# A change to a kernel

A Trainium2 kernel in raw Bass. Each change is traced through the code before it is run; then its result is given, and at the end why.

## The inputs

From the reference program:

~~~python
D_MODEL = 1024
BATCH = 1
SEQ = 256
DEPTH = 2
DEC_BATCH = 8
DEC_SEQ = 16
PAST_LEN = 256
CHUNK = 64
N_HEADS = 16
HEAD_DIM = D_MODEL // N_HEADS
D_FF = 2816
CONV_K = 31
N_A = DEPTH // 2
N_B = DEPTH - N_A
N_SUB = 3
ALPHA = float((2 * DEPTH) ** 0.25)
BETA = float((8 * DEPTH) ** -0.25)
Q_BLOCK = 128
LN_EPS = 1e-5
kernel_name = 'yoco_conformer_fox_stream_step'
_drawn_inputs = setup_inputs
def setup_inputs(seed: int = 0) -> dict:
    key = jax.random.key(seed)
    ks = jax.random.split(key, 40)
    n = lambda i, shape, s: jax.random.normal(ks[i], shape, jnp.float32) * s
    D = D_MODEL
    return {
        'x_prompt': n(0, (BATCH, SEQ, D), 1.0),
        'x_sample': n(1, (DEC_BATCH, DEC_SEQ, D), 1.0),
        'cache_conv': n(2, (N_A, DEC_BATCH, CONV_K - 1, D), 0.5),
        'cache_k': n(3, (DEC_BATCH, PAST_LEN, N_HEADS, HEAD_DIM), 1.0),
        'cache_v': n(4, (DEC_BATCH, PAST_LEN, N_HEADS, HEAD_DIM), BETA),
        'cache_logf': jax.nn.log_sigmoid(3.0 + n(5, (DEC_BATCH, PAST_LEN, N_HEADS), 1.0)),
        'c_prompt': n(6, (BATCH, D), 1.0),
        'c_sample': n(7, (DEC_BATCH, D), 1.0),
        'w_ada': n(8, (DEPTH, D, N_SUB * 3 * D), 0.1 * D ** -0.5),
        'b_ada': n(9, (DEPTH, N_SUB * 3 * D), 0.01),
        'ln_g': 1.0 + n(10, (DEPTH, N_SUB, D), 0.01),
        'ln_b': n(11, (DEPTH, N_SUB, D), 0.01),
        'ffn_w_gate': n(12, (DEPTH, 2, D, D_FF), D ** -0.5),
        'ffn_w_up': n(13, (DEPTH, 2, D, D_FF), D ** -0.5),
        'ffn_w_down': n(14, (DEPTH, 2, D_FF, D), BETA * D_FF ** -0.5),
        'pw1_w': n(15, (N_A, D, 2 * D), D ** -0.5),
        'pw1_b': n(16, (N_A, 2 * D), 0.01),
        'dw_w': n(17, (N_A, CONV_K, D), CONV_K ** -0.5),
        'dw_b': n(18, (N_A, D), 0.01),
        'conv_ln_g': 1.0 + n(19, (N_A, D), 0.01),
        'conv_ln_b': n(20, (N_A, D), 0.01),
        'pw2_w': n(21, (N_A, D, D), BETA * D ** -0.5),
        'pw2_b': n(22, (N_A, D), 0.01),
        'w_ada_kv': n(23, (D, 2 * D), 0.1 * D ** -0.5),
        'b_ada_kv': n(24, (2 * D,), 0.01),
        'w_k': n(25, (D, D), D ** -0.5),
        'w_v': n(26, (D, D), BETA * D ** -0.5),
        'w_f': n(27, (D, N_HEADS), D ** -0.5),
        'b_f': jnp.linspace(1.0, 6.0, N_HEADS, dtype=jnp.float32) + n(28, (N_HEADS,), 0.01),
        'w_q': n(29, (N_B, D, D), D ** -0.5),
        'w_o': n(30, (N_B, D, D), BETA * D ** -0.5),
    }
def setup_inputs(seed=0):
    import zlib
    import numpy as np
    out = dict(_drawn_inputs(seed))
    spreads = {}
    factors = {'cache_logf': 8.0,
     'b_ada': 3.721,
     'pw1_b': 5.351,
     'dw_b': 8.0,
     'conv_ln_g': 8.0,
     'conv_ln_b': 8.0,
     'pw2_b': 7.823,
     'b_ada_kv': 3.964}
    for name, (base, spread) in spreads.items():
        noise = np.random.default_rng([zlib.crc32(name.encode()), seed]).standard_normal(out[name].shape)
        drawn = base * np.exp(spread * noise) if base else spread * noise
        out[name] = __import__('jax').numpy.asarray(drawn.astype(out[name].dtype))
    for name, factor in factors.items():
        out[name] = (out[name] * factor).astype(out[name].dtype)
    return out
~~~

## The kernel

This version passes the check below. Parts that the changes do not touch are left out, as marked.

~~~python
from contextlib import ExitStack
import numpy as np
import concourse.bass as bass
from concourse import mybir
F32 = mybir.dt.float32
F32R = mybir.dt.float32r
ALU = mybir.AluOpType
ACT = mybir.ActivationFunctionType
AX = mybir.AxisListType
P = 128
D = 1024
KT = D // P
SEQ = 256
DB, DS = 8, 16
T = SEQ + DB * DS
FF = 2816
FT = FF // P
PAST = 256
# ... lines 19 to 26 stand in the diff
NG = 1 + DB
ALPHA = float(4 ** 0.25)
EPS = 1e-5
UNIT = 1024
RING = 4
NB32 = T // 32
# ... lines 33 to 35 left out
FFN_UNITS = 2 * FT + 3 * KT
NK = PAST + DS
# ... lines 38 to 54 left out
def _par(name, n):
    PAR[name] = (PAR["_end"][1], n)
    PAR["_end"] = (0, PAR["_end"][1] + n)
PAR["_end"] = (0, 0)
_par("ln_g", 7 * KT)
_par("ln_b", 7 * KT)
_par("cln_g", KT)
_par("cln_b", KT)
_par("b_ada", KT * N_VEC)
# ... lines 64 to 70 stand in the diff
PARTS = tuple((k, 1) for k in range(D // P))
C_ID, C_ONES, C_SELH, C_MP, C_MS, C_HEAD = 0, 128, 256, 512, 640, 656
N_CONST = 664
R_SELH, R_MP, R_MS, R_HEAD = (P + c - C_SELH for c in (C_SELH, C_MP, C_MS, C_HEAD))
N_ROUND = P + N_CONST - C_SELH
NCUM, NCS = DB * NK + SEQ, DB * NK
# ... lines 77 to 80 left out
AT = {job: n for n, job in enumerate(JOBS)}
# ... lines 82 to 86 left out
PLACES = (6 * [LOOP4] + [GAP_A, GAP_B, GAP_E] + [RAW4] + [GAP_A, GAP_B, GAP_C] + [GAP_D, GAP_F, GAP_E]
          + 6 * [LOOP4] + [GAP_A, GAP_B, GAP_E] + 6 * [LOOP4] + [GAP_A, GAP_B, GAP_E] + [GAP_D, GAP_F])
assert len(PLACES) == BLOCKS
# ... lines 90 to 92 left out
        for kq, place in enumerate(places):
# ... lines 94 to 97 left out
PIECE_USES = _piece_uses()
def build_program(nc, W, ADA0, ADA, par_d, con_d, x_d, c_d, conv_d, cw_d, kt_d, v_d, lf_d, wf_d,
                  y_o, kT_o, v_o, lf_o, conv_o, nc_d):
    with ExitStack() as ctx:
        place = [(nc.sbuf_base + 31) // 32 * 32]
        def at(name, shape, offset, dt=F32):
            return nc.alloc_sbuf_tensor_at(name, shape, dt, offset=offset)
        def sb(name, shape, dt=F32):
            n = int(np.prod(shape[1:])) * 4
            o = place[0]
            place[0] += (n + 31) // 32 * 32
            return at(name, shape, o, dt)
        def sem(name):
            return ctx.enter_context(nc.semaphore(name))
# ... lines 112 to 115 left out
        raw = sb("raw", [P, RING, UNIT])
        wH = sb("wH", [P, RING, UNIT], F32R)
        wL = sb("wL", [P, RING, UNIT], F32R)
        araw = sb("araw", [P, 2, 2, 512])
        hid = place[0]
        hidH = sb("hidH", [P, FT, T], F32R)
        hidL = sb("hidL", [P, FT, T], F32R)
        BLK = KT * T * 4
# ... lines 124 to 137 stand in the diff
        kF = at("kF", [P, KT, T], hid + 3 * BLK)
        vS = at("vS", [P, 3, D], hid + 4 * BLK)
        hH_off = hH.manual_sbuf_range[0]
        lfA = at("lfA", [H, NCUM], hH_off)
        lfS = lfA[:, 0:DB * NK].rearrange("h (b n) -> h b n", b=DB)
        lfP = lfA[:, DB * NK:NCUM]
        hL_off = hL.manual_sbuf_range[0]
        piece_at = {"raw": araw, "H": at("gapH", [P, 3, 2, 512], hH_off), "L": at("gapL", [P, 3, 2, 512], hL_off),
                    "Z": at("gapZ", [P, 2, 2, 512], z.manual_sbuf_range[0] + 4096),
                    "D": at("gapD", [P, 6, 2, 512], hid), "E": at("gapE", [P, 4, 2, 512], hid + 4 * BLK)}
# ... lines 148 to 152 left out
        q32 = at("q32", [P, KT, T], hid)
        KA = at("KA", [P, KT, SEQ], hid + 12288)
        VA = at("VA", [P, 2, D], hid + 20480)
        qP = at("qP", [P, 2, 2, SEQ], hid + 28672)
        Kn = at("Kn", [P, KT, DB * DS], araw.manual_sbuf_range[0])
        KTb = at("KTb", [P, 2, KT, PAST], hid + 32768)
# ... lines 159 to 180 left out
        tmp = sb("tmp", [P, 2, T])
        epS = sb("epS", [P, 2, DB * DS])
        zs = sb("zs", [P, T])
        rstd = sb("rstd", [P, T])
        mS = sb("mS", [P, T])
        vC = sb("vC", [P, 3, NB32])
        cS = sb("cS", [P, T])
# ... lines 188 to 194 left out
        mT = at("mT", [P, NB32, 32], zs.manual_sbuf_range[0])
        vT = at("vT", [P, NB32, 32], sqb.manual_sbuf_range[0])
        ncR = at("ncR", [P, NCS + 2 * SEQ], zs.manual_sbuf_range[0])
        ncA = at("ncA", [P, NCS + 2 * SEQ], zs.manual_sbuf_range[0], F32R)
        ncX, ncXL = at("ncX", [P, NCX], sqs.manual_sbuf_range[0]), at("ncXL", [P, NCX], rstd.manual_sbuf_range[0])
        ncXH = at("ncXH", [P, NCX], mS.manual_sbuf_range[0], F32R)
# ... lines 201 to 207 stand in the diff
               at("prS3", [P, 512], sg_off + 4 * NK + 2048)]
        assert sg_off + 4 * NK + 4096 <= epS.manual_sbuf_range[0]
        assert place[0] <= nc.sbuf_usable_end, place[0] - nc.sbuf_usable_end
        gap_c = [at(f"gapC{i}", [P, 2, 512], offset) for i, offset in enumerate(
            (tmp.manual_sbuf_range[0], hid + 4 * KT * UW, o4 + 32 * UW, o4 + 32 * UW + 4096))]
        assert tmp.manual_sbuf_range[0] + 4096 <= zs.manual_sbuf_range[0]
        z0R = at("z0R", [P, T], cS.manual_sbuf_range[0], F32R)
        wfR = at("wfR", [P, KT, 3, H], hid + 65536, F32R)
# ... lines 216 to 218 left out
        bank = [ctx.enter_context(nc.psum_tensor(f"bank{i}", [P, 512], F32)) for i in range(8)]
        MEAN, VAR, ADB = bank[6], bank[4], bank[7]
        def pcol(name, c=0, n=1):
            a = PAR[name][0]
            return par[:, bass.ds(a + c, n)]
        par_in, wf_in, con_in, x_in, c_in, convc_in, lf_in, conv_out = (sem(n) for n in (
            "par_in", "wf_in", "con_in", "x_in", "c_in", "convc_in", "lf_in", "conv_out"))
        land_in = [sem(f"land_in{i}") for i in range(FIRST_CHUNKS)]
        w_in = [sem(f"w_in{i}") for i in range(RING)]
        w_hi = sem("w_hi")
        w_lo = sem("w_lo")
        w_used = sem("w_used")
        piece_in = {p: sem(f"{p}_in") for p in ("raw0", "raw1", "Z0", "Z1", *GAP_B, *GAP_C, *GAP_E, *GAP_F, "H0", "H1", "D0", "D1")}
        a0_mm, a0_tv, a0_mod = (sem(n) for n in ("a0_mm", "a0_tv", "a0_mod"))
        a_mm, a_tv, a_mod = (sem(n) for n in ("a_mm", "a_tv", "a_mod"))
        cact_ok, init_dve, init_pool = sem("cact_ok"), sem("init_dve"), sem("init_pool")
        z_ready = sem("z_ready")
        c_mm, cs_done, xc_done, xcp_done, y0_done, z0_round = (sem(n) for n in (
            "c_mm", "cs_done", "xc_done", "xcp_done", "y0_done", "z0_round"))
        sq_done, sqs_done, ys_done, mean_ok, var_ok = (sem(n) for n in (
            "sq_done", "sqs_done", "ys_done", "mean_ok", "var_ok"))
        ms_done, sd_done = sem("ms_done"), sem("sd_done")
        vr_done, rs_done, zc_done, zn_done = (sem(n) for n in (
            "vr_done", "rs_done", "zc_done", "zn_done"))
        mt_done, vt_done, m2_done, rc_done = (sem(n) for n in ("mt_done", "vt_done", "m2_done", "rc_done"))
        ab0_done, ab_done, hp_done, hs1_done, hs_done, hh_done, hl_done, xa_done = (sem(n) for n in (
            "ab0_done", "ab_done", "hp_done", "hs1_done", "hs_done", "hh_done", "hl_done", "xa_done"))
        sm_done, bp_done = sem("sm_done"), sem("bp_done")
        gm_done = sem("gm_done")
        ep1_done = sem("ep1_done")
# ... lines 249 to 257 stand in the diff
        kv_out, nc_out, fin_out = sem("kv_out"), sem("nc_out"), sem("fin_out")
        nch_done, ncl_done, conr_done, ncp_in, ncs_in, ncr_done, ncx_in, ncx_out = (sem(n) for n in (
            "nch_done", "ncl_done", "conr_done", "ncp_in", "ncs_in", "ncr_done", "ncx_in", "ncx_out"))
        q_done, qp_done, qbd_done, nc_zero, vn_zero = (sem(n) for n in (
            "q_done", "qp_done", "qbd_done", "nc_zero", "vn_zero"))
        ka_in, va_in, kn_in = sem("ka_in"), sem("va_in"), sem("kn_in")
        sk_in, sv_in = ([sem(f"{n}{i}") for i in range(2)] for n in ("sk_in", "sv_in"))
        turn_mm, turned = sem("turn_mm"), sem("turned")
# ... lines 266 to 272 stand in the diff
        LAST_MEANS, LAST_BANKS = 3, (0, 1, 2, 3, 7)
        VECTOR_STREAMS = 1
        FIRST_STREAMS = {0: 1, 2: 2, 3: 3, 4: 5, 5: 6}
        M_S0, M_S1, M_PW2, M_S2, M_KV, M_S3, M_S4, M_O, M_S5 = range(9)
        FFN_M = [M_S0, M_S2, M_S3, M_S5]
# ... lines 278 to 286 left out
        B_CONV, B_CONV_GAP, B_PW2_GAP, B_O_GAP = 9, (10, 11, 12), (13, 14, 15), (34, 35)
        def streams(ap):
            return ap.rearrange("p k (b t) -> p k b t", b=DB)
# ... lines 290 to 293 left out
        def window(ap, q):
            return (ap[:, q:q + SEQ],
                    ap[:, HIST + SEQ:UROW].rearrange("p (b t) -> p b t", b=DB)[:, :, q:q + DS])
# ... lines 297 to 300 left out
        def over_tokens(ap, k):
            return ap.unsqueeze(3).to_broadcast([P, k, DB, DS])
        def piece_tile(place):
            if place in GAP_C:
                return gap_c[int(place[-1])][:]
            return piece_at[place[:-1]][:, int(place[-1])]
# ... lines 307 to 311 left out
            if d % 4 < 3:
                return u4[:, d % 4, g]
            return (u4_own[:], u4_tail[:, 0], u4_tail[:, 1], u4_low[:])[g]
        def shifted_rows(queue, d, t):
            for g in range(4):
# ... lines 317 to 327 stand in the diff
            def w_unit(n, slot, wait=True):
                if wait:
                    sp.wait_ge(w_lo, n - (RING - 1))
                sp.dma_start(raw[:, slot, :], W[n]).then_inc(w_in[slot], 16)
            def w_units(n, count, wait=True):
                for j in range(count):
                    w_unit(n + j, j % RING, wait)
            def piece(s, kq):
                place, before = PLACES[s][kq], PIECE_USES[4 * s + kq][1]
                if before is not None and place in LOOP4:
                    sp.wait_ge(a_mm, eaten(before))
                sp.dma_start(piece_tile(place), ADA[4 * s + kq]).then_inc(piece_in[place], 16)
# ... lines 340 to 342 left out
            def ffn(fi):
# ... lines 344 to 353 left out
                if n_up:
                    w_units(u + 2 * RING, RING)
                    for kq in range(4):
                        w_unit(u + 3 * RING + kq, kq)
                        if kq == 2:
                            mi, e = Z_FREE[fi]
                            sp.wait_ge(hp_done, KT * mi + KT)
                            sp.wait_ge(xa_done, KT * e + KT)
# ... lines 362 to 393 left out
            for p, c in enumerate(FIRST):
# ... lines 395 to 403 left out
            sp.wait_ge(mean_ok, 1)
            sp.dma_start(conv_in[:], conv_d).then_inc(convc_in, 16)
            def conv_tile(d):
                sp.wait_ge(u_done, 2 + d + 1)
                if d > 3:
# ... lines 409 to 420 stand in the diff
                w_units(U_PW1 + RING + RING * i, RING)
                for d in (2 * i - 1, 2 * i):
                    if d >= 0:
                        conv_tile(d)
                if i == 2:
                    piece(B_CONV, 2)
                    piece(B_CONV, 3)
                elif i == 3:
# ... lines 429 to 434 left out
            sp.wait_ge(cv_mm, KT - 2)
            piece(B_CONV_GAP[2], 0)
            sp.wait_ge(cv_mm, KT - 1)
# ... lines 438 to 440 left out
            sp.wait_ge(convst_ok, 1)
            sp.dma_start(conv_o[:, 0:KT - 1], conv_st[:]).then_inc(conv_out, 16)
            sp.dma_start(conv_o[:, KT - 1], conv_end[:]).then_inc(conv_out, 16)
# ... lines 444 to 471 left out
            def new_v(b):
                sp.dma_start(Vn[P - DS:P, b % 2], v_o[SEQ + DS * b:SEQ + DS * b + DS, :]).then_inc(sv_in[b % 2], 16)
# ... lines 474 to 513 left out
        def _(pool):
            g = nc.gpsimd
            def center(n, q):
                pool.wait_ge(cs_done, n + 1)
                if q == 2:
                    pool.wait_ge(xa_done, KT * (n + (n == 0)))
                if q == 0:
                    g.tensor_tensor(z[:, 0, :], z[:, 0, :], cS[:], ALU.subtract).then_inc(y0_done, 1)
                else:
                    ks = slice(2 * q, 2 * q + 2)
                    g.tensor_tensor(xa[:, ks, :], xa[:, ks, :], cS[:].unsqueeze(1).to_broadcast([P, 2, T]),
                                    ALU.subtract).then_inc(xcp_done, 1)
            def add_tile(n, k):
                pool.wait_ge(z_ready, 2 + KT * n + k + 1)
                with_first = n in ROUNDED
                if k == 1 and with_first:
                    pool.wait_ge(y0_done, n + 1)
                    g.tensor_tensor(zs[:], z[:, 0, :], z[:, 1, :], ALU.add).then_inc(ys_done, 1)
                elif k == 2 and not with_first:
                    g.tensor_tensor(zs[:], z[:, 1, :], z[:, 2, :], ALU.add).then_inc(ys_done, 1)
                elif k > 1:
                    pool.wait_ge(ys_done, tiles_before(n) + k - 2 + with_first)
                    g.tensor_tensor(zs[:], zs[:], z[:, k, :], ALU.add).then_inc(ys_done, 1)
            def add_square(n, k):
                pool.wait_ge(sq_done, KT * n + k + 1)
                if k == 1:
                    g.tensor_tensor(sqs[:], sqb[:, 0], sqb[:, 1], ALU.add).then_inc(sqs_done, 1)
                else:
                    pool.wait_ge(sqs_done, sums_before(n) + n + k - 1)
                    g.tensor_tensor(sqs[:], sqs[:], sqb[:, k % 2], ALU.add).then_inc(sqs_done, 1)
# ... lines 544 to 549 left out
            def modulate(mi):
# ... lines 551 to 554 left out
                for k0, nk in PARTS if mi else START_PARTS:
# ... lines 556 to 565 left out
                    g.tensor_tensor(dd, streams(z[:, ks, SEQ:T]),
                                    over_tokens(Am[:, mi % 2, ks, 1:NG], nk), ALU.mult).then_inc(hs1_done, nk)
# ... lines 568 to 570 left out
            def residual(e):
                for k in range(KT):
                    c, first = e * KT + k, 0
                    if e == 1:
                        first = SEQ
                        g.tensor_scalar(xa[:, k, 0:SEQ], z[:, k, 0:SEQ], gA[:, c:c + 1], bP[:, k:k + 1],
                                        ALU.mult, ALU.add)
                    g.tensor_scalar(xa[:, k, first:T], z[:, k, first:T], gA[:, c:c + 1], bA[:, c:c + 1],
                                    ALU.mult, ALU.add).then_inc(xa_done, 1)
# ... lines 580 to 584 left out
            pool.wait_ge(convc_in, 16)
            g.memset(uF[:, :, 0:HIST], 0.0).then_inc(hist_ok, 1)
            g.memset(uF[:, :, UROW:UW], 0.0).then_inc(hist_ok, 1)
            for k in range(KT):
                op = g.tensor_copy(uF[:, k, HIST + SEQ:UROW].rearrange("p (b t) -> p b t", b=DB)[:, :, 0:HIST],
                                   conv_in[:, k])
# ... lines 591 to 610 stand in the diff
            sums(3)
            modulate(3)
            pool.wait_ge(f_mm, 1)
            pool.wait_ge(hl_done, 8 * M_KV + 8)
            modulate(4)
            residual(3)
# ... lines 617 to 619 left out
            def block_q(b):
                for hh in range(2):
                    rows = slice(HD * hh, HD * hh + HD)
                    g.tensor_copy(qbd[rows, b % 2, :, DS * hh:DS * hh + DS],
                                  q32[rows, :, SEQ + DS * b:SEQ + DS * b + DS]).then_inc(qbd_done, 1)
# ... lines 625 to 634 left out
            pool.wait_ge(xa_done, 5 * KT)
# ... lines 636 to 652 left out
        def _(act):
# ... lines 654 to 661 left out
            def shift(n):
                if n in ROUNDED:
                    act.wait_ge(z_ready, 2 + KT * n + 1)
                    a.activation(z0R[:], z[:, 0, :], ACT.Copy).then_inc(z0_round, 1)
                act.wait_ge(c_mm, n + 1)
                a.activation(cS[:], MEAN[:, 0:T], ACT.Copy, scale=float(KT)).then_inc(cs_done, 1)
            def square(n, k):
                if k == 0:
                    act.wait_ge(y0_done, n + 1)
                else:
                    act.wait_ge(z_ready, 2 + KT * n + k + 1)
# ... lines 673 to 677 left out
            def mean_square(n, following=None):
                act.wait_ge(mt_done, n + 1)
                a.activation(mS[:], MEAN[:, 0:T], ACT.Copy).then_inc(ms_done, 1)
                if n == 6:
                    a.activation(cS[:], MEAN[:, 0:T], ACT.Copy, scale=-1.0).then_inc(ms_done, 1)
# ... lines 683 to 686 left out
            def split_h(m, mi, src, dst):
# ... lines 688 to 691 left out
                for k0, nk in PARTS if mi else START_PARTS:
# ... lines 693 to 705 left out
                    a.activation(dst[:, k0:k0 + nk, :], src[:, k0:k0 + nk, :], ACT.Copy).then_inc(hh_done, nk)
# ... lines 707 to 709 left out
            def ffn(fi):
                u = FFN_U[fi]
                def gate_up(i):
                    for j in range(2):
                        f, n = 2 * i + j, u + 4 * i + 2 * j
                        act.wait_ge(w_used, n + 1)
                        act.wait_ge(prod, FT * fi + f + 1)
# ... lines 717 to 719 left out
                        act.wait_ge(prod, FT * fi + f + 3)
                        a.activation(hidH[:, f, :], tmp[:, j, :], ACT.Copy).then_inc(hidh, 1)
# ... lines 722 to 749 left out
            for d in range(KT):
                j, n = d % 2, U_PW1 + 2 * d
                if d == 4:
                    shift(1)
                refill(n + RING, 2 * j)
                act.wait_ge(w_used, n + 2)
                act.wait_ge(u_done, d + 1)
                a.activation(sg[:, j, :], bank[2 * j + 1][:, 0:T], ACT.Sigmoid,
                             bias=pcol("pw1_b", KT + d)).then_inc(sig_done, 1)
                refill(n + RING + 1, 2 * j + 1)
                act.wait_ge(u_done, 2 + d + 1)
# ... lines 761 to 769 stand in the diff
            square(1, KT - 4)
            square(1, KT - 3)
            square(1, KT - 2)
            square(1, KT - 1)
            a.preload_act_table(ACT.Sqrt)
            mean_square(1, ACT.Silu)
            act.wait_ge(a_mm, last_in("H", B_CONV_GAP))
            for k0, nk in PARTS:
                act.wait_ge(zn_done, KT * 1 + k0 + nk)
                for k in range(k0, k0 + nk):
                    a.activation(h32[:, k, :], z[:, k, :], ACT.Silu, bias=pcol("cln_b", k),
                                 scale=pcol("cln_g", k)).then_inc(silu_done, 1)
                act.wait_ge(silu_done, k0 + nk)
# ... lines 783 to 801 left out
            a.activation(wfR[:, :, 0:2, :], wf[:].unsqueeze(2).to_broadcast([P, KT, 2, H]), ACT.Copy).then_inc(wf_hi, 1)
# ... lines 803 to 869 left out
            act.wait_ge(turned, DB)
# ... lines 871 to 884 left out
        def _(dve):
# ... lines 886 to 895 left out
            def modulation(s, bank=ADB):
                dve.wait_ge(a_mm, 4 * s + 6)
                dve.wait_ge(a_mod, s + 1)
                v.transpose(adaT[:].rearrange("p m c -> p (m c)"), bank[:, 0:P]).then_inc(a_tv, 1)
                dve.wait_ge(a_tv, s + 2)
                k = 2 * FIRST_CHUNKS + 4 * s
                v.tensor_tensor(mods[:, bass.ds(k, 4), :], adaT[:, :, 0:NG],
                                pcol("b_ada", k, 4).unsqueeze(2).to_broadcast([P, 4, NG]), ALU.add).then_inc(a_mod, 1)
            def first_modulation(p):
# ... lines 905 to 911 left out
                v.tensor_tensor(mods[:, k:k + 2, :], adaT[:, 0:2, 0:NG],
                                pcol("b_ada", k, 2).unsqueeze(2).to_broadcast([P, 2, NG]), ALU.add).then_inc(a0_mod, 1)
            def center(n, k0, nk):
                dve.wait_ge(cs_done, n + 1)
                v.tensor_tensor(xa[:, k0:k0 + nk, :], xa[:, k0:k0 + nk, :],
                                cS[:].unsqueeze(1).to_broadcast([P, nk, T]), ALU.subtract).then_inc(xc_done, 1)
            def normalise(n, h=None, gap=(), second=bank[5]):
# ... lines 919 to 923 left out
                def scaled(k0, nk):
                    ks = slice(k0, k0 + nk)
                    dve.wait_ge(zc_done, KT * n + k0 + nk)
                    v.tensor_tensor(z[:, ks, :], z[:, ks, :],
                                    rstd[:].unsqueeze(1).to_broadcast([P, nk, T]), ALU.mult).then_inc(zn_done, nk)
# ... lines 929 to 931 left out
                v.tensor_tensor(vC[:, 0], mT[:, :, 0], mT[:, :, 0], ALU.mult).then_inc(m2_done, 1)
# ... lines 933 to 936 left out
                v.tensor_tensor(vC[:, 1], vT[:, :, 0], vC[:, 0], ALU.subtract).then_inc(vr_done, 1)
# ... lines 938 to 942 left out
                v.transpose(rstd[:].rearrange("p (b c) -> p b c", c=32),
                            vC[:, 2].unsqueeze(2).to_broadcast([P, NB32, 32])).then_inc(rs_done, 1)
# ... lines 945 to 974 left out
            def first_streams(n, mi, k):
# ... lines 976 to 982 left out
                v.tensor_tensor(dd, dd, over_tokens(Bm[:, mi % 2, k:k + 1, 1:NG], 1), ALU.add).then_inc(hs_done, 1)
            def prepare_first(pair):
# ... lines 985 to 988 left out
                shift, scale = mods[:, 2 * pair:2 * pair + 2, :], mods[:, KT + 2 * pair:KT + 2 * pair + 2, :]
# ... lines 990 to 993 left out
                v.tensor_tensor(Bm[:, 0, ks], Bm[:, 0, ks], shift, ALU.add).then_inc(ab0_done, 1)
            def prepare(mi):
                _, e, vec, _ = MODS[mi]
                dve.wait_ge(a_mod, 1 + 2 * (vec + 2) - FIRST_CHUNKS // 2)
                shift, scale = mods[:, KT * vec:KT * vec + KT, :], mods[:, KT * vec + KT:KT * vec + 2 * KT, :]
# ... lines 999 to 1002 left out
                v.tensor_tensor(Bm[:, mi % 2], Bm[:, mi % 2], shift, ALU.add).then_inc(ab_done, 1)
            def modulate(mi):
                dve.wait_ge(ab_done, mi)
                for k in range(KT):
                    v.tensor_scalar(kv32[:, k, 0:SEQ], z[:, k, 0:SEQ], Am[:, mi % 2, k, 0:1],
                                    Bm[:, mi % 2, k, 0:1], ALU.mult, ALU.add).then_inc(hp_done, 1)
# ... lines 1009 to 1016 left out
            def gate(r):
                vec = GATE_VEC[r]
                dve.wait_ge(a_mod, 1 + 2 * (vec + 1) - FIRST_CHUNKS // 2)
                v.tensor_scalar(Gm[:, r % 2], mods[:, KT * vec:KT * vec + KT, :], 1.0,
                                1.0 if r in (1, 4) else 0.5, ALU.add, ALU.mult).then_inc(gm_done, 1)
                dve.wait_ge(gm_done, r + 1)
            def add_residual(r, d, src, par2, bias=None):
# ... lines 1024 to 1035 left out
                else:
                    v.scalar_tensor_tensor(epS[:, par2].rearrange("p (b t) -> p b t", b=DB),
                                           src[:, SEQ:T].rearrange("p (b t) -> p b t", b=DB), bias,
                                           G[:, d, 1:NG].unsqueeze(2).to_broadcast([P, DB, DS]),
                                           ALU.add, ALU.mult).then_inc(ep1_done, 1)
                dve.wait_ge(ep1_done, KT * r + d + 1)
                v.tensor_tensor(z[:, d, SEQ:T], epS[:, par2], xa[:, d, SEQ:T], ALU.add).then_inc(z_ready, 1)
            def ffn(fi):
                u, (s, n_up, n_down) = FFN_U[fi], FFN_ADA[fi]
                r, n_ln = FFN_SUB[fi], FFN_LN[fi]
                def gate_up(i):
                    for j in range(2):
                        f, n = 2 * i + j, u + 4 * i + 2 * j
                        dve.wait_ge(w_used, n + 2)
                        dve.wait_ge(sg_done, FT * fi + f + 1)
# ... lines 1051 to 1054 left out
                        dve.wait_ge(hidh, FT * fi + f + 1)
# ... lines 1056 to 1067 left out
                dve.wait_ge(xa_done, KT * (r + 1))
                for dd in range(KT):
# ... lines 1070 to 1081 left out
                    dve.wait_ge(w_used, u + 2 * FT + 3 * dd + 3)
# ... lines 1083 to 1093 left out
            dve.sem_inc(z_ready, 2)
            dve.sem_inc(u_done, 2)
# ... lines 1096 to 1099 left out
            v.tensor_scalar(gA[:], par[:, g0:g0 + 7 * KT], ALPHA, None, ALU.mult)
            v.tensor_scalar(bA[:], par[:, b0:b0 + 7 * KT], ALPHA, None, ALU.mult).then_inc(init_dve, 1)
# ... lines 1102 to 1110 left out
            rest(M_S0, h32, hH, hL, 4, 2)
            rest(M_S0, h32, hH, hL, 6, 2)
            ffn(0)
            gate(1)
            step(v.tensor_tensor(bP[:], pcol("pw2_b", 0, KT), Gm[:, 1, :, 0], ALU.mult))
# ... lines 1116 to 1150 stand in the diff
                v.scalar_tensor_tensor(uP, A[:, 0:SEQ], pcol("pw1_b", d), sg[:, j, 0:SEQ], ALU.add, ALU.mult)
                v.scalar_tensor_tensor(uS, A[:, SEQ:T].rearrange("p (b t) -> p b t", b=DB),
                                       pcol("pw1_b", d), sg[:, j, SEQ:T].rearrange("p (b t) -> p b t", b=DB),
                                       ALU.add, ALU.mult).then_inc(u_done, 1)
                refill(n + RING, 2 * j)
# ... lines 1156 to 1167 stand in the diff
                if r > 1:
                    gate(r)
                for mi in PREP[r]:
                    prepare(mi)
                dve.wait_ge(xa_done, KT * (r + 1))
                for d in range(KT):
# ... lines 1174 to 1176 left out
                    add_residual(r, d, bank[d % RING], d % 2, bias=pcol("pw2_b", d) if with_bias else None)
# ... lines 1178 to 1184 left out
            v.tensor_tensor(wfR[:, :, 2, :], wf[:], wfR[:, :, 0, :].bitcast(F32), ALU.subtract).then_inc(wf_lo, 1)
# ... lines 1186 to 1192 left out
            v.scalar_tensor_tensor(lf_e[:], lf_m[:], -2.0, lf_l[:], ALU.mult, ALU.add).then_inc(lf_chain, 1)
# ... lines 1194 to 1200 left out
            for b in range(DB):
                v.tensor_tensor_scan(lfS[:, b], one_row.to_broadcast([H, NK]), lfS[:, b], 0.0,
                                     ALU.mult, ALU.subtract).then_inc(ncum_done, 1)
            v.tensor_tensor_scan(lfP, one_row.to_broadcast([H, SEQ]), lf_n[:, 0:SEQ], 0.0,
                                 ALU.mult, ALU.subtract).then_inc(ncum_done, 1)
# ... lines 1206 to 1211 left out
            v.tensor_tensor(ncXL[:], ncX[:], ncXH[:].bitcast(F32), ALU.subtract).then_inc(ncl_done, 1)
# ... lines 1213 to 1247 left out
            def out_stream(n):
                _, b = JOBS[n]
                dve.wait_ge(turn_mm, b + 1)
                for hh in range(2):
                    rows = slice(HD * hh, HD * hh + HD)
                    src = bank[7][rows, 0:2 * P].rearrange("p (k c) -> p k c", k=KT)
# ... lines 1254 to 1261 left out
            dve.wait_ge(xa_done, 5 * KT)
# ... lines 1263 to 1279 left out
        def _(pe):
# ... lines 1281 to 1328 left out
            def body_piece(s, kq):
                if kq == 0:
                    pe.wait_ge(a_tv, s + 1)
                place = PLACES[s][kq]
                pe.wait_ge(piece_in[place], 16 * PIECE_USES[4 * s + kq][0] + 16)
                ada_piece(kq, piece_tile(place))
            def loop_piece(s, s0, kq):
                if kq == 0:
                    pe.wait_ge(a_tv, s + 1)
                place = LOOP4[kq]
                pe.wait_ge(piece_in[place], 16 * (s - s0) + 16 * PIECE_USES[4 * s0 + kq][0] + 16)
# ... lines 1340 to 1349 left out
            def shift(n):
# ... lines 1351 to 1356 left out
                else:
                    pe.wait_ge(z_ready, 2 + KT * n + 1)
                    mm(MEAN[:, 0:T], ones, z[:, 0, :], start=True, stop=True).then_inc(c_mm, 1)
            def stats(n, gap=(), second=bank[5]):
# ... lines 1361 to 1364 left out
                for k in range(SUMMED[n] - 1, KT - 1):
                    pe.wait_ge(z_ready, 2 + KT * n + k + 1)
# ... lines 1367 to 1369 left out
                pe.wait_ge(z_ready, 2 + KT * (n + 1))
# ... lines 1371 to 1375 left out
            def ffn(fi):
                u, (s, n_up, n_down) = FFN_U[fi], FFN_ADA[fi]
                m = FFN_M[fi]
                def gate_up(i, block=None):
                    for j in range(2):
                        f, n = 2 * i + j, u + 4 * i + 2 * j
                        pe.wait_ge(prod, FT * fi + f + 1)
# ... lines 1383 to 1398 left out
                for dd in range(KT):
                    pe.wait_ge(z_ready, KT * FFN_LN[fi] + dd + 1)
                    for j, (k0, nk) in enumerate(down_parts(dd)):
                        n = u + 2 * FT + 3 * dd + j
                        pe.wait_ge(hidl, FT * fi + k0 + nk)
# ... lines 1404 to 1425 left out
                for _ in range(n):
                    mm(bank[3][:, 0:256], cact[:, 0:4, :].rearrange("p k c -> p (k c)"),
                       cact[:].rearrange("p k c -> p (k c)"), start=True, stop=True)
            first_pair(0)
            keep_clock(12)
# ... lines 1431 to 1439 stand in the diff
                    for q in range(QUADS):
                        for g in range(4):
                            rows = slice(32 * g, 32 * g + 32)
                            src = window(shifted_tile(d, g), 4 * q)[part]
                            acc = out[rows, 0:SEQ] if part == 0 else \
                                out[rows, SEQ:T].rearrange("p (b t) -> p b t", b=DB)
                            op = mm(acc, weights[:, q, rows], src, start=q == 0, stop=q == QUADS - 1)
                op.then_inc(cv_mm, 1)
            for d in range(KT):
# ... lines 1449 to 1451 left out
                elif d > 1:
                    pe.wait_ge(u_done, d + 1)
                    unit(n, 2 * j, bank[2 * j][:, 0:T], hH, hL)
                    if d == 4:
                        shift(1)
                    unit(n + 1, 2 * j + 1, bank[2 * j + 1][:, 0:T], hH, hL)
                if d in (4, 6):
                    body_piece(B_CONV, d - 4)
# ... lines 1460 to 1465 left out
            pe.wait_ge(u_done, 2 + KT)
            stats(1, B_CONV_GAP, bank[3])
            pe.wait_ge(u_done, 2 + KT)
            def projected(u, n_ln, m, gap, together):
                lead(u, hH, hL, m, units=together)
                for d in range(together, KT):
                    if d == max(2, together):
                        shift(n_ln)
                    if d >= RING:
                        pe.wait_ge(z_ready, 2 + KT * n_ln + d - RING + 1)
# ... lines 1476 to 1621 left out
            def last_mean(k):
                mm(bank[LAST_BANKS[k - LAST_MEANS]][:, 0:T], ident, cS[:], start=False, stop=True).then_inc(c_mm, 1)
# ... lines 1624 to 1634 left out
def _cols(a):
    return np.ascontiguousarray(a.reshape(-1, P).T)
def _weight_stream(i):
    W = np.zeros((N_UNITS, P, UNIT), np.float32)
    def ffn(u, l, j):
# ... lines 1640 to 1643 left out
        for dd in range(KT):
            for q, (k0, nk) in enumerate(down_parts(dd)):
                W[u + 2 * FT + 3 * dd + q, :, 0:nk * P] = down[dd, :, k0:k0 + nk].reshape(P, nk * P)
    def square(u, w):
        W[u:u + KT] = _tiles(w).reshape(KT, P, UNIT)
    ffn(U_FFN0, 0, 0)
    pw1 = _tiles(i["pw1_w"][0]).reshape(2, KT, P, UNIT)
# ... lines 1651 to 1654 left out
    W[U_V:U_V + KT] = i["w_v"].reshape(4, 2, P, 2, 512).transpose(3, 0, 2, 1, 4).reshape(KT, P, UNIT)
    ffn(U_FFN2, 1, 0)
    square(U_Q, i["w_q"][0])
    square(U_O, i["w_o"][0])
    ffn(U_FFN3, 1, 1)
    return W
# ... lines 1661 to 1670 stand in the diff
    con[:, C_ID:C_ID + P] = np.eye(P)
    con[:, C_ONES:C_ONES + P] = 1.0 / D
    con[np.arange(H), C_HEAD + np.arange(H) % KT] = 1.0
    for hf in range(2):
        con[8 * hf + r // DS, C_SELH + P * hf + r] = 1.0
        con[H + 8 * hf + r // DS, C_SELH + P * hf + r] = 1.0
    con[:, C_MP:C_MP + P] = np.where(r[None, :] <= r[:, None], 0.0, NEG)
    con[:, C_MS:C_MS + DS] = np.where(np.arange(DS)[None, :] <= (r % DS)[:, None], 0.0, NEG)
    return con
def kernel(**inputs):
    import concourse.bacc as bacc
    from concourse.bass_utils import run_bass_kernel_spmd as run
    i = {k: np.asarray(v) for k, v in inputs.items()}
    par = np.zeros((P, N_PAR), np.float32)
    def put(name, a):
        a0, n = PAR[name]
        par[:, a0:a0 + n] = a
    one = np.ones((P, KT), np.float32)
    put("ln_g", np.concatenate([one, _cols(i["ln_g"])], 1))
    put("ln_b", np.concatenate([0 * one, _cols(i["ln_b"])], 1))
    put("cln_g", _cols(i["conv_ln_g"]))
    put("cln_b", _cols(i["conv_ln_b"]))
    put("b_ada", np.concatenate([_cols(i["b_ada"][0]), _cols(i["b_ada_kv"]), _cols(i["b_ada"][1])], 1))
# ... lines 1694 to 1700 stand in the diff
    ada0 = ada[:, 0:n0].reshape(2, 4, P, FIRST_CHUNKS, 2, 4, 32).transpose(3, 0, 2, 1, 5, 4, 6)
    ada1 = ada[:, n0:].reshape(4, 2, P, BLOCKS, 4, 4, 32).transpose(3, 0, 2, 1, 5, 4, 6)
    x = np.concatenate([i["x_prompt"].reshape(SEQ, D), i["x_sample"].reshape(DB * DS, D)], 0)
    c = np.zeros((32, D), np.float32)
    c[0:1], c[1:NG] = i["c_prompt"], i["c_sample"]
    def fm(a):
        return np.ascontiguousarray(a.reshape(-1, KT, P).transpose(2, 1, 0))
    arrays = {
        "W": _weight_stream(i), "ADA0": np.ascontiguousarray(ada0.reshape(2 * FIRST_CHUNKS, P, 4, 256)),
        "ADA": np.ascontiguousarray(ada1.reshape(4 * BLOCKS, P, 2, 512)), "par_d": par, "con_d": _constants(),
        "x_d": fm(x), "c_d": fm(c),
        "conv_d": fm(i["cache_conv"][0].reshape(DB * HIST, D)).reshape(P, KT, DB, HIST),
        "cw_d": _tap_blocks(i["dw_w"][0]),
        "kt_d": np.ascontiguousarray(
            i["cache_k"].reshape(DB, PAST, KT, P).transpose(0, 3, 2, 1)),
        "v_d": i["cache_v"].reshape(DB, PAST, D),
        "lf_d": np.ascontiguousarray(i["cache_logf"].transpose(2, 0, 1)),
        "wf_d": np.ascontiguousarray(i["w_f"].reshape(KT, P, H).transpose(1, 0, 2)),
    }
    outs = {"y_o": (P, KT, T), "kT_o": (P, KT, T), "v_o": (T, D), "lf_o": (H, T), "conv_o": (P, KT, HIST * NG)}
# ... lines 1721 to 1734 left out
~~~

## The check

Each version is built for the chip and then run in the instruction-level simulator with its race detector on. The run must end, and the outputs must be finite and agree with the reference within bounds. A version can fail by a data race, a semaphore race, a deadlock, NaN or inf, wrong values, a read of memory that it has not written, or a refusal by the build. The simulator fills memory that was never written with NaN and refuses most reads of bytes that still belong to an earlier tile.

## Change 1, to the kernel above

~~~diff
--- before.py
+++ after.py
@@ -19,8 +19,9 @@
 H, HD = 16, 64
 CK = 31
 HIST = CK - 1
-QUADS = CK // 4
-REST = CK - 4 * QUADS
+QUADS = 6
+INNER = 2
+REST = CK - 4 * QUADS - INNER
 UROW = HIST + SEQ + DB * (HIST + DS)
 UW = UROW + 2
 UR = UROW - 2
@@ -64,7 +65,7 @@
 _par("pw1_b", 2 * KT)
 _par("pw2_b", KT)
 _par("dw_b", KT)
-_par("dw_rest", REST * KT)
+_par("dw_rest", (INNER + REST) * KT)
 _par("b_f", 1)
 N_PAR = PAR["_end"][1]
 START_PARTS = ((0, 1), (1, 1), (2, 2), (4, 2), (6, 2))
@@ -124,14 +125,15 @@
         land = at("land", [P, FIRST_CHUNKS, 2, 4, 256], hid)
         h32 = at("h32", [P, KT, T], hid + 3 * BLK)
         uF = at("uF", [P, KT, UW], hid)
-        taps4 = at("taps4", [P, 2, QUADS + 1, P], hid + 4 * KT * UW)
-        o4 = hid + 4 * KT * UW + 8 * (QUADS + 1) * P
+        taps4 = at("taps4", [P, 2, UNIT], hid + 4 * KT * UW)
+        o4 = hid + 4 * KT * UW + 8 * UNIT
         conv_in = at("conv_in", [P, KT, DB, HIST], o4)
         u4 = at("u4", [P, 3, 4, UW], o4)
         u4_tail = at("u4_tail", [P, 2, UW], o4 + 48 * UW)
         conv_st = at("conv_st", [P, KT - 1, HIST * NG], o4)
         assert o4 + 4 * KT * DB * HIST <= hid + 3 * BLK and o4 + 4 * (KT - 1) * HIST * NG <= hid + 3 * BLK
-        assert o4 + 56 * UW <= hid + 2 * FT * T * 4
+        tapw = at("tapw", [P, KT * 4 * QUADS + 32], o4 + 56 * UW)
+        assert o4 + 56 * UW + 4 * (KT * 4 * QUADS + 32) <= hid + 2 * FT * T * 4
         kvH = at("kvH", [P, KT, T], hid, F32R)
         kvL = at("kvL", [P, KT, T], hid + BLK, F32R)
         kv32 = at("kv32", [P, KT, T], hid + 2 * BLK)
@@ -201,7 +203,8 @@
         conS = at("conS", [P, N_CONST - C_SELH], sqb.manual_sbuf_range[0])
         assert zs.manual_sbuf_range[0] + 4 * (NCS + 2 * SEQ) <= eps.manual_sbuf_range[0]
         om = at("om", [P, 2, P], epS.manual_sbuf_range[0])
-        tapsT = at("tapsT", [P, QUADS, P], tmp.manual_sbuf_range[0])
+        tapsT = at("tapsT", [P, QUADS * P], tmp.manual_sbuf_range[0])
+        assert tmp.manual_sbuf_range[0] + 4 * QUADS * P <= zs.manual_sbuf_range[0]
         sg_off = sg.manual_sbuf_range[0]
         conv_end = at("conv_end", [P, HIST * NG], sg_off)
         prS = [at("prS0", [P, NK], sg_off), at("prS1", [P, 512], sg_off + 4 * NK), at("prS2", [P, NK], hid + 65536),
@@ -249,9 +252,10 @@
         sg_done, prod, hidh, hidl = (sem(n) for n in ("sg_done", "prod", "hidh", "hidl"))
         hist_ok, sig_done, u_done, cv_mm, convst_ok = (sem(n) for n in (
             "hist_ok", "sig_done", "u_done", "cv_mm", "convst_ok"))
-        taps_in = [sem(f"taps_in{i}") for i in range(3)]
+        taps_in, taps_made = sem("taps_in"), sem("taps_made")
         u4_in = [sem(f"u4_in{i}") for i in range(4)]
-        silu_done, rest_done = sem("silu_done"), sem("rest_done")
+        silu_done, rest_done, pool_taps, taps_moved = (sem(n) for n in (
+            "silu_done", "rest_done", "pool_taps", "taps_moved"))
         kf_done, vs_done, f_mm, lf_chain, ncum_done, lfo_done = (sem(n) for n in (
             "kf_done", "vs_done", "f_mm", "lf_chain", "ncum_done", "lfo_done"))
         wf_hi, wf_lo, f_low = sem("wf_hi"), sem("wf_lo"), sem("f_low")
@@ -266,7 +270,6 @@
         s_mm, nm_done, p_done, ri_done, pn_done, t_mm, pt_done, pv_mm, pv_free = (sem(n) for n in (
             "s_mm", "nm_done", "p_done", "ri_done", "pn_done", "t_mm", "pt_done", "pv_mm", "pv_free"))
         y_done = sem("y_done")
-        TAP_PLACE = ((0, 0), (1, 0), (0, 1), (1, 1), (0, 2), (2, 0), (0, 3), (1, 2))
         GATE_VEC = [V_L0 + 2, V_L0 + 5, V_L0 + 8, V_L1 + 2, V_L1 + 5, V_L1 + 8]
         MODS = [(-1, 0, V_L0, False), (0, 1, V_L0 + 3, False), (2, 2, V_L0 + 6, False),
                 (3, 3, V_KV, True), (3, 3, V_L1, False), (4, 4, V_L1 + 3, False), (5, 5, V_L1 + 6, False)]
@@ -317,11 +320,9 @@
                 queue.dma_start(shifted_tile(d, g)[32 * t:32 * t + 32, 0:UR], uF[32 * g:32 * g + 32, d, t:t + UR])\
                     .then_inc(u4_in[d % 4], 16)
         def tap_tile(d):
-            s = TAP_PLACE[d][0]
-            return tapsT[:] if s == 2 else taps4[:, s, 0:QUADS]
-        def load_taps(queue, d):
-            queue.dma_start(tap_tile(d), cw_d[d].rearrange("p (q c) -> p q c", q=QUADS))\
-                .then_inc(taps_in[TAP_PLACE[d][0]], 16)
+            return tapsT[:] if d % 3 == 2 else taps4[:, d % 3, 0:QUADS * P]
+        def two_parts(ap):
+            return ap[:, 0:SEQ], ap[:, SEQ:T].rearrange("p (b t) -> p b t", b=DB)
         block = ctx.enter_context(nc.Block())
         @block.sync
         def _(sp):
@@ -409,12 +410,7 @@
                     sp.wait_ge(cv_mm, d - 3)
                 for t in range(2):
                     shifted_rows(sp, d, t)
-                if 2 < d < KT - 1:
-                    sp.wait_ge(cv_mm, d - 2)
-                    load_taps(sp, d - 1 if d < KT - 2 else KT - 1)
-            load_taps(sp, 0)
-            load_taps(sp, 1)
-            load_taps(sp, KT - 3)
+            sp.dma_start(tapw[:], cw_d).then_inc(taps_in, 16)
             piece(B_CONV, 0)
             piece(B_CONV, 1)
             for i in range(4):
@@ -591,20 +587,60 @@
             op.then_inc(hist_ok, 1)
             pool.wait_ge(bp_done, 1)
             residual(1)
+            def make_taps(d):
+                if d == 0:
+                    pool.wait_ge(taps_in, 16)
+                elif d > 2:
+                    pool.wait_ge(cv_mm, d - 2)
+                n = 4 * QUADS
+                g.tensor_tensor(tap_tile(d).rearrange("p (n c) -> p n c", n=n),
+                                tapw[:, n * d:n * d + n].unsqueeze(2).to_broadcast([P, n, 32]),
+                                tapw[:, n * KT:n * KT + 32].unsqueeze(1).to_broadcast([P, n, 32]), ALU.mult)\
+                    .then_inc(taps_made, 1)
+            def inner_taps(d):
+                pool.wait_ge(xa_done, KT + d + 1)
+                pool.wait_ge(u_done, 2 + d + 1)
+                for q, to in enumerate((z[:, d], rstd)):
+                    if q == 1 and d > 0:
+                        pool.wait_ge(pool_taps, 3 * d)
+                    for part in range(2):
+                        op = g.tensor_scalar(two_parts(to)[part], window(uF[:, d], 4 * QUADS + q)[part],
+                                             pcol("dw_rest", KT * q + d), None, ALU.mult)
+                    op.then_inc(pool_taps, 1)
+                pool.wait_ge(pool_taps, 3 * d + 2)
+                g.tensor_tensor(z[:, d, :], z[:, d, :], rstd[:], ALU.add).then_inc(pool_taps, 1)
+            def shift_taps(d):
+                pool.wait_ge(cs_done, 2)
+                pool.wait_ge(rest_done, 2 * REST * (d + 1))
+                g.tensor_tensor(z[:, d, :], z[:, d, :], cS[:], ALU.subtract).then_inc(taps_moved, 1)
+            make_taps(0)
+            inner_taps(0)
+            inner_taps(1)
+            make_taps(1)
+            inner_taps(2)
+            make_taps(2)
+            inner_taps(3)
+            make_taps(3)
+            shift_taps(1)
             center(1, 0)
-            for k in range(1, KT - 1):
+            shift_taps(2)
+            for d in range(4, KT):
+                inner_taps(d)
+                make_taps(d)
+                add_tile(1, d - 3)
+                add_square(1, d - 3)
+                shift_taps(d - 1)
+            shift_taps(KT - 1)
+            for t in range(KT):
+                to = conv_st[:, t] if t < KT - 1 else conv_end[:]
+                g.tensor_copy(to[:, 0:HIST], uF[:, t, SEQ:SEQ + HIST])
+                op = g.tensor_copy(
+                    to[:, HIST:].rearrange("p (b t) -> p b t", b=DB),
+                    uF[:, t, HIST + SEQ:UROW].rearrange("p (b t) -> p b t", b=DB)[:, :, DS:DS + HIST])
+            op.then_inc(convst_ok, 1)
+            for k in range(5, KT - 1):
                 add_tile(1, k)
                 add_square(1, k)
-                if k == 4:
-                    pool.wait_ge(u_done, 2 + KT)
-                    pool.wait_ge(cv_mm, k + 1)
-                    for d in range(KT):
-                        to = conv_st[:, d] if d < KT - 1 else conv_end[:]
-                        g.tensor_copy(to[:, 0:HIST], uF[:, d, SEQ:SEQ + HIST])
-                        op = g.tensor_copy(
-                            to[:, HIST:].rearrange("p (b t) -> p b t", b=DB),
-                            uF[:, d, HIST + SEQ:UROW].rearrange("p (b t) -> p b t", b=DB)[:, :, DS:DS + HIST])
-                    op.then_inc(convst_ok, 1)
             sums(2)
             modulate(2)
             residual(2)
@@ -761,9 +797,6 @@
                 if d > 3:
                     act.wait_ge(cv_mm, d - 3)
                 shifted_rows(act, d, 2)
-                if d == KT - 1:
-                    act.wait_ge(cv_mm, KT - 3)
-                    load_taps(act, KT - 2)
                 shifted_rows(act, d, 3)
                 if d > 3:
                     square(1, d - 4)
@@ -1116,35 +1149,25 @@
             v.tensor_tensor(bP[:], bP[:], bA[:, KT:2 * KT], ALU.add).then_inc(bp_done, 1)
             dve.wait_ge(hist_ok, 3)
             def rest_taps(d):
-                total = (rstd, mS)[d % 2]
-                acc = (total[:, 0:SEQ], total[:, SEQ:T].rearrange("p (b t) -> p b t", b=DB))
-                shift = (cS[:, 0:SEQ], cS[:, SEQ:T].rearrange("p (b t) -> p b t", b=DB))
-                if d > 0:
-                    dve.wait_ge(cs_done, 2)
-                if d > 1:
-                    dve.wait_ge(z_ready, 2 + KT + d - 1)
+                acc = two_parts(z[:, d])
+                dve.wait_ge(pool_taps, 3 * d + 3)
                 for q in range(REST):
-                    w = pcol("dw_rest", KT * q + d)
+                    w = pcol("dw_rest", KT * (INNER + q) + d)
                     for part in range(2):
-                        src = window(uF[:, d], 4 * QUADS + q)[part]
-                        if q == 0 and d == 0:
-                            op = v.tensor_scalar(acc[part], src, w, None, ALU.mult)
-                        elif q == 0:
-                            op = v.scalar_tensor_tensor(acc[part], src, w, shift[part], ALU.mult, ALU.subtract)
-                        else:
+                        src = window(uF[:, d], 4 * QUADS + INNER + q)[part]
+                        if q > 0:
                             dve.wait_ge(rest_done, 2 * REST * d + 2 * q + part - 1)
-                            op = v.scalar_tensor_tensor(acc[part], src, w, acc[part], ALU.mult, ALU.add)
-                        op.then_inc(rest_done, 1)
+                        v.scalar_tensor_tensor(acc[part], src, w, acc[part], ALU.mult, ALU.add).then_inc(rest_done, 1)
             def conv_out_tile(d):
                 dve.wait_ge(cv_mm, d + 1)
-                dve.wait_ge(xa_done, KT + d + 1)
-                dve.wait_ge(rest_done, 2 * REST * (d + 1))
-                v.scalar_tensor_tensor(z[:, d, :], bank[4 + d % 2][:, 0:T], pcol("dw_b", d), (rstd, mS)[d % 2][:],
+                if d > 0:
+                    dve.wait_ge(taps_moved, d)
+                else:
+                    dve.wait_ge(rest_done, 2 * REST)
+                v.scalar_tensor_tensor(z[:, d, :], bank[4 + d % 2][:, 0:T], pcol("dw_b", d), z[:, d, :],
                                        ALU.add, ALU.add).then_inc(z_ready, 1)
             for d in range(KT):
                 j, n = d % 2, U_PW1 + 2 * d
-                if d > 2:
-                    rest_taps(d - 3)
                 dve.wait_ge(sig_done, d + 1)
                 A = bank[2 * j]
                 uP, uS = window(uF[:, d], HIST)
@@ -1156,12 +1179,13 @@
                 refill(n + RING + 1, 2 * j + 1)
                 if d > 2:
                     conv_out_tile(d - 3)
-            rest_taps(KT - 3)
+                if 0 < d < 4:
+                    rest_taps(d - 1)
+                if d > 2:
+                    rest_taps(d)
             conv_out_tile(KT - 3)
-            rest_taps(KT - 2)
+            modulation(B_CONV)
             conv_out_tile(KT - 2)
-            modulation(B_CONV)
-            rest_taps(KT - 1)
             conv_out_tile(KT - 1)
             normalise(1, (M_PW2, h32, hH, hL), B_CONV_GAP, bank[3])
             def projected(u, r, n_ln, with_bias, gap):
@@ -1431,9 +1455,8 @@
             ffn(0)
             def taps(d):
                 out = bank[4 + d % 2]
-                place, use = TAP_PLACE[d]
-                weights = tap_tile(d)
-                pe.wait_ge(taps_in[place], 16 * use + 16)
+                weights = tap_tile(d).rearrange("p (q c) -> p q c", q=QUADS)
+                pe.wait_ge(taps_made, d + 1)
                 pe.wait_ge(u4_in[d % 4], 256 * (d // 4) + 256)
                 pe.wait_ge(z_ready, 2 + KT + d - 1)
                 for part in range(2):
@@ -1661,10 +1684,8 @@
 def _tap_blocks(w):
     taps = np.zeros((4 * QUADS, D), np.float32)
     taps[:] = w[:4 * QUADS]
-    cw = np.zeros((KT, 4, 32, QUADS, 4, 32), np.float32)
-    c = np.arange(32)
-    cw[:, :, c, :, :, c] = taps.reshape(QUADS, 4, KT, 4, 32).transpose(4, 2, 1, 0, 3)
-    return cw.reshape(KT, P, QUADS * P)
+    of = taps.reshape(QUADS, 4, KT, 4, 32).transpose(1, 4, 2, 0, 3).reshape(P, KT * 4 * QUADS)
+    return np.concatenate([of, np.tile(np.eye(32, dtype=np.float32), (4, 1))], 1)
 def _constants():
     con = np.zeros((P, N_CONST), np.float32)
     r = np.arange(P)
@@ -1694,7 +1715,7 @@
     put("pw1_b", _cols(i["pw1_b"]))
     put("pw2_b", _cols(i["pw2_b"]))
     put("dw_b", _cols(i["dw_b"]))
-    put("dw_rest", np.concatenate([_cols(i["dw_w"][0][4 * QUADS + q]) for q in range(REST)], 1))
+    put("dw_rest", np.concatenate([_cols(i["dw_w"][0][4 * QUADS + q]) for q in range(INNER + REST)], 1))
     par[0:H, PAR["b_f"][0]] = i["b_f"]
     ada = np.concatenate([i["w_ada"][0], i["w_ada_kv"], i["w_ada"][1]], 1)
     n0 = 256 * FIRST_CHUNKS
~~~

### Trace

1. Hunks in order.
- Constants: QUADS 7→6, INNER=2, REST=31-24-2=5. `dw_rest` grows from 24 to 56 columns of `par`.
- SBUF: `taps4` is reshaped, `tapw` is new at o4+56*UW, `tapsT` is flat with an assert.
- Semaphores: `taps_in` becomes single; `taps_made`, `pool_taps` and `taps_moved` are new; `TAP_PLACE` is gone.
- Helpers: `tap_tile` rotates by d%3; `two_parts` is new.
- SP: eight tap loads become one `tapw` DMA.
- Pool: `make_taps`, `inner_taps`, `shift_taps`; the `conv_st` copies move.
- ACT: its tap load goes.
- DVE: `rest_taps` accumulates in z, `conv_out_tile` adds z, `modulation(B_CONV)` moves up one tile.
- PE: waits `taps_made`.
- Host: `_tap_blocks` is compact; `dw_rest` has seven rows.

2. Is every tap applied once? PE covers 4q+t for q 0..5, taps 0..23. Pool uses window 24+q, q=0,1. DVE uses window 26+q, q=0..4, so 26..30. Weight columns are KT*q+d for Pool and KT*(2+q)+d for DVE, and the host concatenates rows 24..30 in that order. The sum is complete.

3. Are the blocks built on chip the old ones? The host transpose (1,4,2,0,3) gives partition 32t+c and column 24k+4q+g. `make_taps` multiplies column n=4q+g by the identity row c, giving tile[32t+c, 128q+32g+c'] = w[4q+t, 128k+32g+c] when c=c', else 0. PE slices `weights[:, q, rows]` with rows 32g..32g+31, the same layout. The shapes are [P,24,32] on all three operands, all SBUF fp32, legal on GpSimd; 24*32=768=QUADS*P.

4. Bytes. UROW=30+256+8*46=654 and UW=656. o4 = hid+20992+8192 = hid+29184, as before since 8*(7+1)*128=8192. `tapw` spans hid+65920 to hid+66816, and the hid region ends at 67584. `u4_tail` ends where `tapw` begins; gapE ends at hid+65536. `wfR` at hid+65536 does overlap `tapw`, but ACT writes it in code after the Silu of normalisation 1. That follows conv_out(7), PE taps(7) and `taps_made` 8, so the last `tapw` read is over. The places of `u4_own` and `u4_low` are left out. `tapsT` is 3072 bytes, exactly `tmp`. `par` grows 128 bytes; the SBUF total cannot be formed.

5. Who used `tapw` and the tap slots earlier? `tapw` overlaps hidL tiles 20 and 21. SP issues its DMA after `sp.wait_ge(mean_ok, 1)`, behind FFN0's PE reads. Pool's first write to `taps4` waits `taps_in` 16, inheriting that. `make_taps(2)` writes `tmp` after inner_taps(2) has waited u_done 5, long after FFN0's uses.

6. Slot reuse: `make_taps(d)` for d>2 waits cv_mm d-2, so tile d-3 in the same slot has been consumed. d=3: cv_mm 1. d=5: 3. d=7: 5. Later residents: gapC0 lies on `tmp` and piece 0 waits cv_mm 6; the last `tapsT` tile is 5. gapC1 lies on slot 0, last used by tile 6; the printed wait before the omitted lines is cv_mm 7. Slot 1, holding tile 7, has no gapC tenant. All agree.

7. Can Pool write z[:, d] too early? `inner_taps(d)` waits xa_done 8+d+1, so residual(1) has read it. It also waits u_done 3+d, which implies the pw1 matmul ran on all of hH/hL, hence every modulation read of z and every `rstd` read of normalisation 0 ended. u_done 3 also implies hist_ok 3, so the uF history is written. `gapZ` overlaps z tiles 2 to 7. The contents of RAW4 are left out, though the old code also wrote z here.

8. `rstd` on Pool: the second product for d waits pool_taps 3d, after the previous sum; the sum waits 3d+2 and brings 3d+3. For d=0: 1, 2, 3; d=4: 13, 14, 15; d=7: 22, 23, 24. These waits also answer the skill's GPSIMD warning about consecutive Pool instructions. normalise(1) rewrites `rstd` only after rest_taps(7) waited 24.

9. DVE chain: `rest_taps(d)` waits 3d+3. Operation index i=2q+part waits rest_done 10d+i-1, so i-2, same part, has completed. For d=0, i=2 waits 1; the last, i=9, waits 8. The skill's VectorE page warns that the per-op DRAIN does not make a same-engine read after write safe, and each here has a semaphore wait. `shift_taps(d)` waits rest_done 10(d+1) and cs_done 2; `conv_out_tile(d)` waits taps_moved d, and for d=0 rest_done 10. Tile 0 is centred afterwards by `center(1, 0)`, whose cs_done 2 needs c_mm 2, after z_ready 11. The subtraction of cS happens once per tile.

10. Deadlock, first trips. Pool makes taps 0, inner 0 at u_done 3, inner 1 at 4. DVE d=1 then rest_taps(0) needs 3: present. DVE d=2 gives u_done 5, rest_taps(1) needs 6: present. Pool makes 1, inner 2, makes 2, inner 3 at u_done 6, which DVE d=3 gives before conv_out(0). conv_out(0) needs cv_mm 1 and taps_made 1; the PE placement of `taps` is in omitted lines, though shift(1) at PE d=4 needs taps(0) earlier. ACT d=4 runs shift(1) on z_ready 11. Pool's make 3 needs cv_mm 1, shift_taps(1) rest_done 20, shift_taps(2) rest_done 30, from DVE d=3, whose rest_taps(3) needs pool_taps 12: already there.

11. Middle and last trips. Pool d=4: inner 4 at u_done 7, make 4 at cv_mm 2, add_tile(1,1) at z_ready 12 from conv_out(1) with taps_moved 1. add_square(1,1) needs ACT's square in its d=5 trip, which needs u_done 8. DVE gets there after rest_taps(4), needing pool_taps 15: already given. Pool d=7: inner 7 at u_done 10, make 7 at cv_mm 5, add_tile(1,4) at z_ready 15 from conv_out(4) with taps_moved 4 from the d=5 trip. add_square(1,4) needs the square after ACT's loop, which waits on nothing later from Pool. DVE's rest_taps(7) gets 24, so shift_taps(7) gets 80. No cycle.

12. Does the earlier `modulation(B_CONV)` block PE? It waits a_mm 42. taps(7) waits z_ready 10+7-1=16, reached by conv_out(5), which still precedes modulation. Only pieces after a wait on conv_out(6) would hang; pieces 0 and 2 are in the loop, the other two are in omitted lines.

13. `conv_st` covers u4 slot 0, last tile 4. The explicit cv_mm 5 wait is gone, but `make_taps(7)` waits cv_mm 5 on the same engine, and inner_taps(7) waited u_done 10, which also frees `sg` for `conv_end`. add_tile and add_square run k=1..4 then 5, 6: the old order.

14. Weighing: no printed line gives a fault. The riskiest new access is Pool's write of z[:, d] and `rstd` amid the convolution, closed by `pool.wait_ge(u_done, 2 + d + 1)` with the `pool_taps` chain. Residual risk sits in the unseen PE piece order and the space total. The forecast is a pass.

Verdict before the run: it passes the check (chance of passing: 83 in 100).

### Result

The version passed the check. It also gave the right result on a Trainium2 chip.

## Why change 1 passed

A near version failed with a data race:

~~~text
RaceCondition: Single-core race (core 0)
WRITE(z_50) without proper synchronization with prior op READ(z_50) which is Pool instruction #63, but this WRITE is only synchronized with Pool instructions through #62.
Prior Instruction I-1376 :  PL TensorScalarPtr wait:S[bp_done]>=1 out=[dt.float32@xa_49_set:[[3072, 128], [1, 256]]] in=[dt.float32@z_50_set:[[3072, 128], [1, 256]], dt.float32@gA_106_set+8:[[56, 128], [1, 1]], dt.float32@bP_108_set:[[8, 128], [1, 1]]] op0=AluOpType.mult reverse0=False op1=AluOpType.add reverse1=False apply_transpose=False is_tensor_scalar_addr=False is_scalar_tensor_tensor=False is_tensor_tensor_scan=False negate_second_output=False 
[cut]
~~~

From that version to this one:

~~~diff
--- before.py
+++ after.py
@@ -599,4 +599,5 @@
                     .then_inc(taps_made, 1)
             def inner_taps(d):
+                pool.wait_ge(xa_done, KT + d + 1)
                 pool.wait_ge(u_done, 2 + d + 1)
                 for q, to in enumerate((z[:, d], rstd)):
~~~

The easiest place to break is Pool's first write into `z[:, d]`. `inner_taps(d)` puts a tap product there, while `residual(1)` on the same queue reads `z` to form `xa`. The deciding line is `pool.wait_ge(xa_done, KT + d + 1)`. Each tile's second `tensor_scalar` in `residual(1)` increments `xa_done`, so tile 0 asks for 9 and tile 7 for 16.

The near version lacks only that line and keeps `pool.wait_ge(u_done, 2 + d + 1)`. Its message names Pool instruction #63, I-1376, a read of `z_50` with `gA` and `bP`, waiting on `bp_done`. That is the prompt half of `residual(1)`, likely tile 0. The write was ordered only through #62. The write is not shown in the cut message; it is likely the first product of `inner_taps(0)`. `u_done` comes from DVE and shows that the earlier `hH`/`hL` readers are done, but says nothing about Pool's own residual read.

The rule that a Pool write must wait for an earlier Pool read comes from the message. The skill's GPSIMD page adds that consecutive Pool instructions are no barrier between cores.

The rest holds from the code: the `pool_taps` counts order `z` and `rstd`, `taps_moved` or `rest_done` precedes each `conv_out_tile`, and `cv_mm` frees each tap slot.

The trace in hindsight. The forecast was right. Step 7 decided it: it names "xa_done 8+d+1, so residual(1) has read it".

Step 14 is false where it says the write of `z[:, d]` is "closed by `pool.wait_ge(u_done, 2 + d + 1)` with the `pool_taps` chain". The near version has both and still raced; the `xa_done` wait closes the read by `residual(1)`.

Step 1 is false where it gives SP eight tap loads: the old code issued seven on SP (tiles 0, 1, 5, 2, 3, 4 and 7) and one on ACT (tile 6), so eight is the total of both queues. That slip does not touch the forecast.

The other numbers recount correctly, among them the `tapw` span, `pool_taps` 24, `rest_done` 80 and `a_mm` 42.

Left-out lines underlay parts of steps 4 (`u4_own`, `u4_low`, the space total), 7 (RAW4), 10 (where PE calls `taps`) and 12 (the other two pieces). The pass settles that the build had room and that no race or deadlock arose there in the simulator; the chip run gave the right result.

To carry over. To be carried over: when a change makes Pool write in place over a tile that an earlier Pool instruction reads, check for a wait or an explicit drain that covers that reader's completion; another engine's semaphore such as `u_done` may not cover it.
